# A change to a kernel

A Trainium2 kernel in Tile. Each change is traced through the code before it is run; then its result is given, and at the end why.

## The inputs

From the reference program:

~~~python
D_MODEL = 1024
BATCH = 1
SEQ = 2048
DEPTH = 1
D_MIX = D_MODEL
HEAD_DIM = 64
ATT_WIDTH = D_MIX // 2
N_Q_HEADS = ATT_WIDTH // HEAD_DIM
N_KV_HEADS = 2
Q_WIDTH = N_Q_HEADS * HEAD_DIM
KV_WIDTH = N_KV_HEADS * HEAD_DIM
HY_WIDTH = D_MIX - ATT_WIDTH
HY_ORDER = 2
IN_PROJ_WIDTH = Q_WIDTH + 2 * KV_WIDTH + (HY_ORDER + 1) * HY_WIDTH
D_FF = 4 * D_MODEL
GRID_W = 64
Q_BLOCK = 128
ROPE_THETA = 10000.0
SHORT_CONV = 3
FILTER_EMB = 33
FILTER_HIDDEN = 64
N_DIRS = 2
N_FILT = HY_ORDER * N_DIRS * HY_WIDTH
SHORT_DECAY_PCT = 0.3
LONG_DECAY_PCT = 1.5
DECAY_TARGET = 1e-2
EPS = 1e-6
kernel_name = 'hymba_attn_hyena_encoder'
~~~

The reference program's inputs, by name, type and shape:

~~~text
x: float32 [1, 2048, 1024]
norm1_g: float32 [1, 1024]
w_in: float32 [1, 1024, 2304]
q_norm_g: float32 [1, 64]
k_norm_g: float32 [1, 64]
hy_conv_w: float32 [1, 3, 1536]
hy_conv_b: float32 [1, 1536]
filt_w1: float32 [1, 33, 64]
filt_b1: float32 [1, 64]
filt_w2: float32 [1, 64, 64]
filt_b2: float32 [1, 64]
filt_w3: float32 [1, 64, 64]
filt_b3: float32 [1, 64]
filt_w4: float32 [1, 64, 2048]
filt_freq: float32 [1, 64]
filt_deltas: float32 [1, 2048]
hy_skip_d: float32 [1, 2, 512]
attn_out_g: float32 [1, 512]
hy_out_g: float32 [1, 512]
w_out: float32 [1, 1024, 1024]
norm2_g: float32 [1, 1024]
w_mlp_in: float32 [1, 1024, 4096]
w_mlp_out: float32 [1, 4096, 1024]
final_g: float32 [1024]
~~~

## The kernel

This version passes the check below. Parts that the changes do not touch are left out, as marked.

~~~python
import math
from contextlib import ExitStack
from itertools import chain, islice
import numpy as np
import concourse.bass as bass
import concourse.tile as tile
from concourse import mybir
from concourse.masks import make_identity
F32 = mybir.dt.float32
F32R = mybir.dt.float32r
I32 = mybir.dt.int32
AF = mybir.ActivationFunctionType
ALU = mybir.AluOpType
AX = mybir.AxisListType
PSUM = bass.MemoryType.PSUM
DRAM = bass.MemoryType.DRAM
P = 128
SEQ = 2048
DM = 1024
NT = SEQ // P
ND = DM // P
HD = 64
NQ = 8
NKV = 2
G = NQ // NKV
QW = NQ * HD
HYW = 512
DFF = 4096
NF = DFF // 256
EPS = 1e-6
RSQRT_BITS = float(0x5F3759DF)
def f32(ap):
    return ap.bitcast(F32)
class Ctx:
    pass
def setup(tc, ctx, a):
    nc = tc.nc
    k = Ctx()
    k.nc, k.tc, k.a = nc, tc, a
    k.cpool = ctx.enter_context(tc.tile_pool(name="cpool", bufs=1))
    k.dram = ctx.enter_context(tc.tile_pool(name="dram", bufs=1, space=DRAM))
    k.ident = k.cpool.tile([P, P], F32, name="ident")
    make_identity(nc, k.ident)
    k.identr = k.cpool.tile([P, P], F32R, name="identr")
    nc.vector.tensor_copy(out=k.identr[:], in_=k.ident[:])
    k.norm = k.cpool.tile([P, 4], F32, name="norm")
    aligned(k.cpool, 64)
    k.q_d = k.dram.tile([NQ, P, SEQ], F32, name="q_d")
    k.k_d = k.dram.tile([NKV, 2, P, SEQ], F32, name="k_d")
    k.v_d = k.dram.tile([NT, P, NKV, HD], F32, name="v_d")
    k.aT_d = k.dram.tile([2, DM, SEQ], F32, name="aT_d")
    k.att_d = k.dram.tile([SEQ, QW], F32, name="att_d")
# ... lines 53 to 59 stand in the diff
    k.H_d = k.dram.tile([7, NF, 2, P, 512], F32, name="H_d")
    k.u_d = k.dram.tile([3 * HYW, SEQ], F32, name="u_d")
    return k
def aligned(pool, n):
    pool.tile([P, n // 4], F32, name="gap", bufs=1)
def sbuf(k, name, bufs=1, **kw):
    return k.tc.tile_pool(name=name, bufs=bufs, reuse_waits="tile", **kw)
class Banks:
    def __init__(self, k, name, single, double=()):
        self.bufs = {**dict(single), **dict(double)}
        self.double = dict(double)
        assert sum(self.bufs.values()) + sum(self.double.values()) <= 8
        self.cm = k.tc.tile_pool(name=name, bufs=1, space=PSUM, reuse_waits="tile")
    def __enter__(self):
        self.pool = self.cm.__enter__()
        return self
    def __exit__(self, *e):
        return self.cm.__exit__(*e)
    def get(self, tag, name, dtype=F32):
        shape = [P, 2, 512] if tag in self.double else [P, 512]
        return self.pool.tile(shape, dtype, name=name, tag=tag, bufs=self.bufs[tag])
def rstd_steps(k, pool, ssq, n, width, name, got):
    nc = k.nc
    y = pool.tile([P, width], F32, name=name + "y")
    r = pool.tile([P, width], F32, name=name, bufs=2)
    e = pool.tile([P, width], F32, name=name + "e")
    nc.vector.tensor_scalar(out=y[:], in0=ssq, scalar1=1.0 / n, scalar2=EPS, op0=ALU.mult, op1=ALU.add)
    yield
    nc.scalar.activation(out=e[:], in_=y[:], func=AF.Sqrt)
    yield
    nc.vector.reciprocal(out=r[:], in_=e[:])
    nc.vector.tensor_mul(out=e[:], in0=r[:], in1=r[:])
    nc.vector.scalar_tensor_tensor(out=e[:], in0=e[:], scalar=-0.5, in1=y[:], op0=ALU.mult, op1=ALU.mult)
    nc.vector.scalar_tensor_tensor(out=r[:], in0=e[:], scalar=1.5, in1=r[:], op0=ALU.add, op1=ALU.mult)
    got.append(r)
def rstd_from_root(*args):
    got = []
    pump(rstd_steps(*args, got), 3)
    return got[0]
def spaced(gen, n):
    for i, _ in enumerate(gen):
# ... lines 101 to 111 left out
def in_order(tc):
    e = mybir.EngineType
    return tc.manual_schedule(engines={e.PE, e.DVE, e.Activation, e.Pool})
def pump(gen, n=1):
    for _ in range(n):
        if gen is None or next(gen, "done") == "done":
            return
def mm3(k, out, l_hi, l_lo, r_hi, r_lo, start, stop):
    mm = k.nc.tensor.matmul
    mm(out, l_hi, r_hi, start=start, stop=False)
    mm(out, l_hi, r_lo, start=False, stop=False)
    mm(out, l_lo, r_hi, start=False, stop=stop)
XL, FL = 1, 3
def qkv_proj(k, pa, ps, side):
# ... lines 126 to 131 left out
    nc.scalar.dma_start(out=k.g1[:], in_=a["norm1_g"][0].rearrange("(d p) -> p d", p=P),
                        allow_slow_non_contiguous=True)
# ... lines 134 to 139 left out
    def load_w(c0, c1):
        for d in range(ND):
            raw = pa.tile([P, c1 - c0], F32, name=f"wraw{c0}", bufs=2)
# ... lines 143 to 150 left out
    def normed(t, xt):
        xs = pa.tile([P, DM], F32, name="xs", bufs=XL + 1)
        ssq = pa.tile([P, 1], F32, name="ssq")
        nc.scalar.activation(out=xs[:], in_=xt[:], func=AF.Square, accum_out=ssq[:])
        r = rstd_from_root(k, pa, ssq[:], DM, 1, "rstd")
        nc.scalar.mul(out=xs[:], in_=xt[:], mul=r[:])
        return xs
    def turned(t, xs):
        hi = pa.tile([P, ND, P], F32R, name="ah", bufs=2)
        lo = pa.tile([P, ND, P], F32R, name="al", bufs=2)
        for d0 in range(0, ND, 4):
            tp = ps.get("tp", "tp")
            for d in range(4):
                nc.tensor.transpose(tp[:, d * P:(d + 1) * P], xs[:, (d0 + d) * P:(d0 + d + 1) * P], k.ident[:])
            c = tp[:].rearrange("p (d t) -> p d t", t=P)
            nc.scalar.copy(out=hi[:, d0:d0 + 4], in_=c)
            nc.vector.tensor_sub(out=lo[:, d0:d0 + 4], in0=c, in1=f32(hi[:, d0:d0 + 4]))
        for i, part in enumerate((hi, lo)):
            nc.sync.dma_start(out=k.aT_d[i, :, t * P:(t + 1) * P].rearrange("(d p) t -> p d t", p=P), in_=f32(part[:]))
        return hi, lo
    def project(hi, lo, c0, cw):
        o = ps.get("qk", "qkv")
        for d in range(ND):
            mm3(k, o[:, :cw], hi[:, d], lo[:, d], wh[:, d, c0:c0 + cw], wl[:, d, c0:c0 + cw], d == 0, d == ND - 1)
        return o
    NH = NQ + NKV
    def taken(t, oq, okv):
        y = pa.tile([P, NH, HD], F32, name="y", bufs=2)
        nc.scalar.copy(out=y[:, :NQ], in_=oq[:].rearrange("p (h e) -> p h e", e=HD))
        nc.scalar.copy(out=y[:, NQ:], in_=okv[:, :P].rearrange("p (h e) -> p h e", e=HD))
        v = pa.tile([P, NKV, HD], F32, name="v")
        nc.scalar.copy(out=v[:], in_=okv[:, P:2 * P].rearrange("p (h e) -> p h e", e=HD))
        nc.sync.dma_start(out=k.v_d[t], in_=v[:])
        z = pa.tile([P, NH, HD], F32, name="z", bufs=2)
        nc.scalar.activation(out=z[:, :NQ], in_=oq[:].rearrange("p (h e) -> p h e", e=HD), func=AF.Square)
        nc.scalar.activation(out=z[:, NQ:], in_=okv[:, :P].rearrange("p (h e) -> p h e", e=HD), func=AF.Square)
        cs = pa.tile([P, 2, HD], F32, name="cs", bufs=2)
        nc.sync.dma_start(out=cs[:], in_=a["rope"][t * P:(t + 1) * P])
        for i, s in enumerate((slice(0, NQ), slice(NQ, NH))):
            n = s.stop - s.start
            nc.gpsimd.tensor_mul(out=y[:, s], in0=y[:, s], in1=qkg[:, i:i + 1].to_broadcast([P, n, HD]))
        w = pa.tile([P, NH, HD], F32, name="w", bufs=2)
        nc.gpsimd.tensor_mul(out=w[:], in0=y[:], in1=cs[:, 0:1].to_broadcast([P, NH, HD]))
        return y, z, w, cs
    def norm_rope(t, y, z, w, cs):
        ss = pa.tile([P, NH], F32, name="ss")
# ... lines 197 to 207 left out
        hl = pa.tile([P, NH, 2, HD], F32R, name="hl", bufs=FL)
        nc.scalar.copy(out=hl[:, :, 0], in_=w[:])
# ... lines 210 to 217 left out
    def finish(t, hl, kk, g):
        tp = ps.get("tq", "tq", F32R)
        for h in range(4):
            src = hl[:, 4 * g + h] if g < 2 else kk[:, h // 2, h % 2]
            nc.tensor.transpose(tp[:, h * P:(h + 1) * P], src.rearrange("p a e -> p (a e)"), k.identr[:])
        qs = pa.tile([P, 4, P], F32R, name="qs", bufs=3)
        nc.scalar.copy(out=qs[:], in_=f32(tp[:]).rearrange("p (h t) -> p h t", t=P))
        ts = slice(t * P, (t + 1) * P)
        if g < 2:
            dst = k.q_d[4 * g:4 * g + 4, :, ts].rearrange("h p t -> p h t")
# ... lines 228 to 230 left out
    xt, xs, aT, yz, hl = {}, {}, {}, {}, {}
# ... lines 232 to 269 left out
def u_proj(k, pu, ps):
# ... lines 271 to 273 left out
    H, NB = 512, 4
# ... lines 275 to 292 left out
        raw = pu.tile([P, ND, P], F32, name="uraw", bufs=2)
# ... lines 294 to 309 left out
    for _ in rest:
# ... lines 311 to 355 left out
def load_q(k, n):
# ... lines 357 to 359 left out
    src = k.q_d[kv * G:(kv + 1) * G, :, t * P:(t + 1) * P].rearrange("h p t -> p h t")
# ... lines 361 to 368 left out
def attention(k, a1, ps, side):
# ... lines 370 to 394 left out
        nc.scalar.copy(out=u.q2[HD:], in_=s[HD:].rearrange("p (h t) -> p h t", t=P))
    def weights(u, j):
# ... lines 397 to 430 left out
        nc.vector.reciprocal(out=r, in_=fv[:, :, HD])
# ... lines 432 to 450 left out
    total = NKV * NT * 16
    done = None
    due = 0.0
    pump(side, START)
    for step in range(-AHEAD, total + FIN + 1):
# ... lines 456 to 469 left out
        if len(hold) >= RUN + LAG or step >= total and hold:
            for x in hold[:RUN]:
                weighted(*x)
            if hold[RUN - 1][1] == 15:
                done, end = hold[0][0], step + FIN
            del hold[:RUN]
        if done and step >= end:
            finish(done)
            done = None
# ... lines 479 to 488 left out
FIN = 3
# ... lines 490 to 492 left out
NRAW = 4
def mix_weights(k, pool, part):
    nc, a = k.nc, k.a
    wo, raws = [], []
    for c in range(4):
        r0 = (4 * part + c) * P
        raw = pool.tile([P, DM], F32, name="oraw", tag="raw", bufs=NRAW)
        (nc.scalar if part else nc.sync).dma_start(out=raw[:], in_=a["w_out"][0, r0:r0 + P, :])
        raws.append(raw)
    yield
    for c, raw in enumerate(raws):
        g = k.go[:, 4 * part + c:4 * part + c + 1]
        hi, lo = (k.wa.tile([P, DM], F32R, name="wo", tag="op", bufs=NOP) for _ in range(2))
        nc.scalar.mul(out=hi[:], in_=raw[:], mul=g)
        nc.vector.scalar_tensor_tensor(out=lo[:], in0=raw[:], scalar=g, in1=f32(hi[:]),
                                       op0=ALU.mult, op1=ALU.subtract)
        wo.append((hi, lo))
        yield wo
def mix_setup(k, pool):
    nc, a = k.nc, k.a
    k.go = k.wa.tile([P, 8], F32, name="go")
    nc.scalar.dma_start(out=k.go[:, 0:4], in_=a["attn_out_g"][0].rearrange("(c p) -> p c", p=P),
                        allow_slow_non_contiguous=True)
# ... lines 516 to 524 stand in the diff
    hi = k.wa.tile([P, 4, P], F32R, name="oh", bufs=2)
    lo = k.wa.tile([P, 4, P], F32R, name="ol", bufs=2)
    k.nc.scalar.copy(out=hi[:], in_=src)
    k.nc.vector.tensor_sub(out=lo[:], in0=src, in1=f32(hi[:]))
    return hi, lo
def att_operands(k, ps, t, got):
    nc = k.nc
    ax = k.wa.tile([P, QW], F32, name="mx", bufs=2)
    nc.sync.dma_start(out=ax[:], in_=k.att_d[t * P:(t + 1) * P, :])
    yield
    yield
    sq = k.wa.tile([P, 4, P], F32, name="sq")
    ssq = k.wa.tile([P, 16], F32, name="assq", bufs=2)[:, :1]
    nc.scalar.activation(out=sq[:].rearrange("p c t -> p (c t)"), in_=ax[:], func=AF.Square, accum_out=ssq)
    tp = ps.get("s", "at")
    for c in range(4):
        nc.tensor.transpose(tp[:, c * P:(c + 1) * P], ax[:, c * P:(c + 1) * P], k.ident[:])
# ... lines 542 to 558 stand in the diff
    for c in range(4):
        mm3(k, d[:], hi[:, c], lo[:, c], wo[c][0][:, js], wo[c][1][:, js], c == 0, c == 3)
        yield
    k.nc.vector.scalar_tensor_tensor(out=h, in0=d[:], scalar=r[:], in1=h, op0=ALU.mult, op1=ALU.add)
def att_part(k, pool, ps, ts):
    nc, x = k.nc, k.a["x"][0]
    ops = []
    yield from att_operands(k, ps, ts[0], ops)
    for i, t in enumerate(ts):
        nxt = []
        steps = att_operands(k, ps, ts[i + 1], nxt) if i + 1 < len(ts) else iter(())
        for j in range(2):
            at = slice(t * P, (t + 1) * P), slice(j * 512, (j + 1) * 512)
            h = pool.tile([P, 512], F32, name="h", bufs=HB)
            nc.sync.dma_start(out=h[:], in_=x[at])
            for _ in project(k, ps, j, h[:], k.wo0, *ops):
                pump(steps)
                yield
            nc.sync.dma_start(out=k.h_d[at], in_=h[:])
        ops = nxt
CYCLE = (5, 1), (1, 0), (2, 0), (3, 1), (6, 0), (4, 1), (7, 0)
USES = 1, 2, 6, 7, 5, 3, 4
def products(n):
    return [(i - back, p) for i in range(n + 1) for p, back in CYCLE if 0 <= i - back < n]
def left_sums(engine, s1, s2, s3, s4, a11, a12, a21, a22):
    engine.tensor_add(out=s1, in0=a21, in1=a22)
    engine.tensor_sub(out=s2, in0=s1, in1=a11)
    engine.tensor_sub(out=s3, in0=a11, in1=a21)
    engine.tensor_sub(out=s4, in0=a12, in1=s2)
def right_sums(engine, t1, t2, t3, b11, b12, b22):
    engine.tensor_sub(out=t1, in0=b12, in1=b11)
# ... lines 590 to 663 stand in the diff
    nc, a = k.nc, k.a
    NB = 2 * DFF // 256
    raws, sums, ops, blk = {}, {}, {}, {}
    k.mi = None
    def load(n):
        raws[n] = []
        for i in range(2):
            raw = mo.tile([P, ND, P], F32, name="w1raw", tag="raw", bufs=NRAW)
            f0 = n % (NB // 2) * 256 + i * P
            nc.sync.dma_start(out=raw[:], in_=a["w_mlp_in"][0, :, f0:f0 + P].rearrange("(d p) f -> p d f", p=P))
            raws[n].append(raw)
    def prepare(n, p):
        if p == 1:
            if n == 0:
                load(1)
            q = {f"{r + 1}{c + 1}": raws[n][r][:, 4 * c:4 * c + 4] for r in range(2) for c in range(2)}
            sums[n] = {1: q["11"], 2: q["12"], 4: q["22"], 0: q}
        if p == 6:
            t = [k.mi.tile([P, 4, P], F32, name=f"ws{i}", bufs=1 + (i == 3))[:] for i in range(4)]
            q = sums[n][0]
            left_sums(nc.gpsimd if n else nc.vector, *t, q["11"], q["12"], q["21"], q["22"])
            sums[n].update({3: t[3], 5: t[0], 6: t[1], 7: t[2]})
        op = k.wa.tile([P, 2, 4, P], F32R, name="wop", tag="op", bufs=NOP)
        nc.scalar.copy(out=op[:, 0], in_=sums[n][p])
        nc.vector.tensor_sub(out=op[:, 1], in0=sums[n][p], in1=f32(op[:, 0]))
        ops[n, p] = op
        if p == 4 and n + 2 < NB:
            load(n + 2)
    def right(p):
        j = M_SLOT[p]
        nc.sync.dma_start(out=f32(k.ml[j][:]), in_=k.mo_d[j])
        nc.scalar.copy(out=k.mh[j][:], in_=f32(k.ml[j][:]))
        nc.vector.tensor_sub(out=k.ml[j][:], in0=f32(k.ml[j][:]), in1=f32(k.mh[j][:]))
    def tile(name, bufs):
        return k.mi.tile([P, 512], F32, name=name, bufs=bufs)
    def extra(name, tag, bufs):
        return k.wa.tile([P, 512], F32, name=name, tag=tag, bufs=bufs)
    def add(x, u, name="r", bufs=4, t=None):
# ... lines 702 to 704 left out
    def keep(n, p, t):
        half, f = n // (NB // 2), n % (NB // 2)
        nc.sync.dma_start(out=k.H_d[p - 1, f, half], in_=t[:])
    def square(t, vector):
        if vector:
            nc.vector.scalar_tensor_tensor(out=t[:], in0=t[:], scalar=0.0, in1=t[:], op0=ALU.max, op1=ALU.mult)
# ... lines 711 to 773 left out
def mlp_out(k, pool, ps):
# ... lines 775 to 781 left out
    held = {"o": [pool.tile([P, DM], F32, name="o", bufs=4)], "wr": [], "ah": [], "x": [], "bh": [], "ar": []}
    def get(name, shape, bufs, dtype=F32):
        if held[name]:
            return held[name].pop()
        return pool.tile(shape, dtype, name=name, bufs=bufs)
# ... lines 787 to 797 left out
        held[name] = [new()]
# ... lines 799 to 801 left out
        held[name] = [new()]
    x1, x2, hraw, wraw, hops, wops, last = {}, {}, {}, {}, {}, {}, {}
    def load_w(t, r, c, f, queue=nc.sync):
        queue.dma_start(out=t[:], in_=w_out[r, f, :, c * 512:(c + 1) * 512])
        return t
    def load(i):
        p, f = steps[i]
        queue = nc.sync if i else nc.scalar
        hraw[i] = t = raw_h()
        if p == 3:
            t0, kh = f // 2, f % 2
            src = k.H_d[p - 1, 8 * kh:8 * kh + 8, t0 // 4, :, t0 % 4 * P:(t0 % 4 + 1) * P]
            nc.sync.dma_start(out=t[:].rearrange("p (f e) -> p f e", e=P), in_=src.rearrange("f p e -> p f e"))
        else:
            queue.dma_start(out=t[:].rearrange("p (g e) -> p g e", g=2), in_=k.H_d[p - 1, f].rearrange("g p e -> p g e"))
        if p == 1:
            x1[f] = load_w(kept(), 0, 0, f, queue)
        elif p == 6:
            x2[f] = load_w(kept(), 1, 1, f)
            wraw[i] = load_w(raw_w(), 0, 1, f)
        elif p == 4:
            load_w(x2[f], 1, 0, f)
        elif p == 5:
            wraw[i] = load_w(raw_w(), 0, 0, f), load_w(raw_w(), 0, 1, f)
            last[f] = [load_w(raw_w(), 1, 1, f)]
    def split_w(out, src):
        nc.scalar.copy(out=out[0], in_=src)
        nc.vector.tensor_sub(out=out[1], in0=src, in1=f32(out[0]))
    def prepare(i):
        p, f = steps[i]
        raw = hraw.pop(i)
# ... lines 833 to 838 left out
        if p in (1, 7, 2):
            src = (x1 if p == 1 else x2)[f]
        elif p == 6:
            nc.gpsimd.tensor_sub(out=x2[f][:], in0=x2[f][:], in1=wraw.pop(i)[:])
            nc.gpsimd.tensor_add(out=x1[f][:], in0=x1[f][:], in1=x2[f][:])
            src = x1[f]
        elif p == 4:
            src = raw_w()
            nc.gpsimd.tensor_sub(out=src[:], in0=x2[f][:], in1=x1[f][:])
        else:
            b11, src = wraw.pop(i)
# ... lines 850 to 865 left out
    def done(p, t, y):
# ... lines 867 to 869 left out
        if p == 1:
            if t % 2 == 0:
                pair = get("o", [P, DM], 4)
# ... lines 873 to 875 left out
        elif p in (6, 7):
# ... lines 877 to 883 left out
    def final(s, t):
        h = hs[s, t]
        o = get("o", [P, DM], 4)
        ssq = pool.tile([P, 1], F32, name="fs", bufs=2)
# ... lines 888 to 989 left out
def filter_taps(k, f1, ps):
# ... lines 991 to 997 left out
        nc.scalar.copy(out=w4h[:, c], in_=w4[:])
        nc.vector.tensor_sub(out=w4l[:, c], in0=w4[:], in1=f32(w4h[:, c]))
    dl = f1.tile([P, 16], F32, name="dl")
    nc.sync.dma_start(out=dl[:], in_=a["filt_deltas"][0].rearrange("(c p) -> p c", p=P),
                      allow_slow_non_contiguous=True)
# ... lines 1003 to 1006 left out
    first = f1.tile([P, 2, 4], F32, name="first")
    skip = f1.tile([P, 2, 4], F32, name="skip")
    nc.sync.dma_start(out=skip[:], in_=a["hy_skip_d"][0].rearrange("o (c p) -> p o c", p=P),
                      allow_slow_non_contiguous=True)
    for b in range(4):
        s = slice(b * 512, (b + 1) * 512)
        for i in range(2):
            tr = f1.tile([P, 512], F32, name="tr", bufs=2)
            nc.sync.dma_start(out=tr[:], in_=a["trow"][i:i + 1, s].to_broadcast([P, 512]))
            for o in range(2):
                for ct in range(4):
                    ci = o * 8 + i * 4 + ct
                    cs = slice(ct * P, (ct + 1) * P)
                    ex = f1.tile([P, 512], F32, name="ex", bufs=2)
                    nc.scalar.activation(out=ex[:], in_=tr[:], func=AF.Exp, scale=dn[:, ci:ci + 1])
                    d = ps.get("u", "ft")
                    for part, w in enumerate((w4h, w4l)):
                        nc.tensor.matmul(d[:], w[:, o * 2 + i, cs], k.hc[:, i, s], start=part == 0, stop=part == 1)
                    tp = f1.tile([P, 512], F32, name="taps", bufs=3)
                    nc.vector.tensor_mul(out=tp[:], in0=d[:], in1=ex[:])
                    if i == 1 and b == 0:
                        nc.vector.memset(tp[:, 0:1], 0.0)
                    if i == 0 and b == 0:
                        nc.vector.tensor_copy(out=first[:, o, ct:ct + 1], in_=tp[:, 0:1])
                    nc.sync.dma_start(out=k.taps_d[o, cs, i * SEQ + b * 512:i * SEQ + (b + 1) * 512], in_=tp[:])
                    nc.scalar.activation(out=ex[:], in_=tp[:], func=AF.Abs,
                                         accum_out=ab[:, o, ct, 4 * i + b:4 * i + b + 1])
                    yield
    total = f1.tile([P, 2, 4], F32, name="total")
    nc.vector.tensor_reduce(out=total[:], in_=ab[:], axis=AX.X, op=ALU.add)
    nc.vector.tensor_mul(out=skip[:], in0=skip[:], in1=total[:])
    nc.vector.tensor_add(out=first[:], in0=first[:], in1=skip[:])
    for o in range(2):
        nc.sync.dma_start(out=k.taps_d[o, :, 0:1].rearrange("(c p) t -> p c t", p=P), in_=first[:, o].unsqueeze(2),
# ... lines 1041 to 1046 stand in the diff
EDGES = 0, 16
class Tables:
    def __init__(self, k, pool, half):
        self.k, self.pool, self.half = k, pool, half
        self.keys = [*EDGES, *range(1, 16)]
        self.ready = {}
        for _ in EDGES:
            self.ahead()
    def ahead(self):
        if not self.keys:
            return
        nc, half, k1 = self.k.nc, self.half, self.keys.pop(0)
        if k1 in EDGES:
            t = self.pool.tile([P, 2, P], F32, name=f"te{half}", bufs=2)
            nc.sync.dma_start(out=t[:], in_=self.k.a["dft_edges"][half, k1 // 16])
        else:
            t = self.pool.tile([P, 1, P], F32, name=f"tw{half}", bufs=TB)
            nc.sync.dma_start(out=t[:, 0], in_=self.k.a["dft_turns"][half, k1 - 1])
        self.ready[k1] = t
def blocks(ap):
    return ap.rearrange("c t -> (c t)").rearrange("(g p m) -> p g m", p=P, m=P)
class Feed:
    def __init__(self, k, name, table, src, engines, bufs, wait=0):
        self.k, self.engines = k, engines
        self.xb, self.eb = bufs
        self.pool = sbuf(k, name, side="right")
        self.mem = self.pool.__enter__()
        self.table = self.mem.tile([P, table.shape[1]], F32, name="table")
        k.nc.sync.dma_start(out=self.table[:], in_=table)
        self.src = [(blocks(v), gb) for v in src for gb in range(v.shape[0] * v.shape[1] // (4 * P * P))]
        self.limit = len(self.src) - wait
# ... lines 1078 to 1080 left out
    def fill(self, fold=True):
        more = True
        while more:
            more = False
            if self.loaded < self.limit and self.loaded - self.folded < self.xb:
                view, gb = self.src[self.loaded]
# ... lines 1087 to 1095 left out
    def fold(self, x):
        engine = self.engines[self.folded % len(self.engines)](self.k.nc)
        e = self.mem.tile([P, 4, P], F32, name="e", bufs=self.eb)
        back = x[:][:, :, ::-1][:, :, :HF]
        engine.tensor_add(out=e[:, :, :HF], in0=x[:, :, :HF], in1=back)
        engine.tensor_sub(out=e[:, :, HF:], in0=x[:, :, :HF], in1=back)
        return e
    def get(self):
        self.fill()
        self.used += 1
        return self.e.pop(0)
    def close(self):
        self.pool.__exit__(None, None, None)
def unload(k, A, s, n):
    nc = k.nc
    to = A[:, 4 * n:4 * n + 4]
    dst = to.rearrange("p g (k r c) -> p (g k) r c", r=2, c=4)
    src = s[:].rearrange("p (k r c) -> p k r c", r=2, c=4)
    copy, scale = ((nc.scalar.copy, nc.scalar.mul), (nc.vector.tensor_copy, nc.vector.tensor_scalar_mul))[n % 2]
# ... lines 1115 to 1119 left out
def fwd_dft(k, ps, tables, Af, j):
    res = []
    for i, k1 in enumerate(EDGES if j == 0 else (j,)):
        t = tables.ready.pop(k1)
        d = ps.get("x", "X")
# ... lines 1125 to 1127 left out
        res.append((k1, d))
    return res
def taps_ahead(k, ps):
    with sbuf(k, "ft", side="right") as ft:
        yield from filter_taps(k, ft, ps)
    k.feed = Feed(k, "tx", k.a["dft_taps"], [k.taps_d[0], k.taps_d[1]], FOLD, FEED_F)
def filter_dft(k, g1, ps, side):
    nc, a = k.nc, k.a
    A = g1.tile([P, P, P], F32, name="A")[:]
# ... lines 1137 to 1139 left out
    for o in range(2):
        tables = Tables(k, g1, 0)
        for gb in range(32):
            s = ps.get("s", "fs")
            e = k.feed.get()
            for g in range(4):
                nc.tensor.matmul(s[:, g * P:(g + 1) * P], e[:, g], k.feed.table[:], start=True, stop=True)
            unload(k, A, s, gb)
            if o == 0 and 8 <= gb < 16 and gb % 2:
                k.wo0 = next(k.weights)
            if o == 0 and gb >= 24:
                pump(side)
        if o == 0:
# ... lines 1153 to 1159 stand in the diff
            for k1, d in fwd_dft(k, ps, tables, Af, j):
                f = g1.tile([P, 2, HYW], F32, name="F", bufs=3)
                nc.scalar.mul(out=f[:], in_=d[:], mul=rot[:, k1, 0:1])
                for ri in range(2):
                    nc.vector.scalar_tensor_tensor(out=f[:, ri], in0=d[:, 1 - ri], scalar=rot[:, k1, 1 + ri:2 + ri],
                                                   in1=f[:, ri], op0=ALU.mult, op1=ALU.add)
                nc.sync.dma_start(out=k.F_d[o, k1], in_=f[:])
            pump(side, PUMP_F[1])
def vec(nc):
    return nc.vector
# ... lines 1170 to 1183 stand in the diff
        if gb == 8:
            fwd, inv = (Tables(k, c1, half) for half in range(2))
        e = k.feed.get()
        for b in range(2):
            s = ps.get("s", "cs")
            for g in range(2):
                nc.tensor.matmul(s[:, g * 256:(g + 1) * 256], e[:, 2 * b + g], k.feed.table[:], start=True, stop=True)
            unload(k, A, s, 2 * gb + b)
    k.feed.fill()
    def product(k1, d):
        F = c1.tile([P, 2, HYW], F32, name="F", bufs=FB)
        y = F[:]
        nc.sync.dma_start(out=y, in_=k.F_d[o, k1])
        t2 = c1.tile([P, 2, HYW], F32, name="t2", bufs=2)
# ... lines 1198 to 1205 left out
    def put(f, s):
        nc.scalar.copy(out=Af[:, f], in_=s[:].rearrange("p (g c) -> p g c", c=4))
    def inverse(j, ys):
        for i, k1 in enumerate(EDGES if j == 0 else (j,)):
            t, y = inv.ready.pop(k1), ys[i]
            if j == 0:
                s = ps.get("s", "b")
# ... lines 1213 to 1215 left out
                continue
            for ri in range(2):
                s = ps.get("s", "b")
# ... lines 1219 to 1221 left out
    pump(side, PUMP_C[0])
    for j in range(16):
# ... lines 1224 to 1227 left out
        hold.append((j, [product_sums(*x) for x in got]))
        if len(hold) > 2:
            inverse(*hold.pop(0))
        pump(side, PUMP_C[1])
    while hold:
        inv.ahead()
        inverse(*hold.pop(0))
        pump(side, PUMP_C[2])
    def turned(gb):
        b = c1.tile([P, 2, 512], F32, name="b", bufs=2)
        for half in range(2):
            tp = ps.get("s", "bt")
            for g in range(4):
                nc.tensor.transpose(tp[:, g * P:(g + 1) * P], A[:, (4 * gb + g) * 2 + half], k.ident[:])
            nc.scalar.copy(out=b[:, half], in_=tp[:])
# ... lines 1243 to 1270 stand in the diff
    return p, q
def filter_features():
    f = np.float32
    t = np.linspace(0.0, 1.0, SEQ, dtype=f)
    bands = 16
    w = (f(2.0 * math.pi) * np.arange(SEQ, dtype=f) / f(SEQ)).astype(f)
    ang = (w[:, None] * np.linspace(1e-4, bands - 1, bands, dtype=f)[None, :]).astype(f)
    z = np.concatenate([t[:, None], np.cos(ang), -np.sin(ang)], axis=-1).astype(f)
    p, q = filter_positions()
    return (np.ascontiguousarray(np.concatenate([z[p].T, z[q].T], axis=0)),
            np.ascontiguousarray(np.stack([t[p], t[q]])))
# ... lines 1282 to 1284 left out
def dft_tables():
# ... lines 1286 to 1300 left out
    for half in range(2):
# ... lines 1302 to 1308 left out
    at = (np.arange(HF) - 63.5)[:, None]
    turns = np.zeros((2, 15, P, P))
    edges = np.zeros((2, 2, P, 2, P))
    for f in range(17):
        cs, sn = np.cos(at * ang[f]), np.sin(at * ang[f])
# ... lines 1314 to 1324 left out
def rope_table():
    row = np.repeat(np.arange(SEQ // 64, dtype=np.float32), 64)
    col = np.tile(np.arange(64, dtype=np.float32), SEQ // 64)
    half = HD // 2
    inv = np.float32(10000.0) ** (-np.arange(0, half, 2, dtype=np.float32) / np.float32(half))
    inv = inv.astype(np.float32)
    t = np.zeros((SEQ, 2, HD), np.float32)
    for i, pos in enumerate((row, col)):
# ... lines 1333 to 1345 left out
          "attn_out_g", "hy_out_g", "w_out", "norm2_g", "w_mlp_in", "w_mlp_out", "final_g"]
def encoder_layer(tc, a):
    with ExitStack() as ctx:
        k = setup(tc, ctx, a)
        with sbuf(k, "hid") as hid, sbuf(k, "early") as k.early:
            k.hc = hid.tile([P, 2, SEQ], F32R, name="hc")
            with sbuf(k, "p1", 2) as p1, sbuf(k, "f1") as f1:
                with Banks(k, "ps1", {"tp": 2, "qk": 3, "tq": 2, "fl": 1}) as ps:
                    qkv_proj(k, p1, ps, filter_hidden(k, f1, ps))
            with sbuf(k, "at") as at, sbuf(k, "up") as up:
                with Banks(k, "ps2", {"st": 2, "sc": 3, "o": 1, "u": 2}) as ps:
# ... lines 1357 to 1376 stand in the diff
            mlp_out(k, out, ps)
def kernel(**inputs):
    import concourse.bacc as bacc
    from concourse.bass_utils import run_bass_kernel_spmd
    nc = bacc.Bacc("TRN2", target_bir_lowering=False, num_devices=1)
    arrays, a = {}, {}
    given = {n: np.ascontiguousarray(inputs[n]) for n in INPUTS}
    given.update(constants())
    for name, v in given.items():
        arrays[f"in_{name}"] = v
        a[name] = nc.dram_tensor(f"in_{name}", v.shape, mybir.dt.from_np(v.dtype), kind="ExternalInput").ap()
    a["out"] = nc.dram_tensor("out", (1, SEQ, DM), F32, kind="ExternalOutput").ap()
# ... lines 1389 to 1392 left out
~~~

## The check

Each version is built for the chip and then run in the instruction-level simulator with its race detector on. The run must end, and the outputs must be finite and agree with the reference within bounds. A version can fail by a data race, a semaphore race, a deadlock, NaN or inf, wrong values, a read of memory that it has not written, or a refusal by the build. The simulator fills memory that was never written with NaN and refuses most reads of bytes that still belong to an earlier tile. Tile gives a tile its slot at its first write; tiles of one tag take their slots in the order in which the code first writes them, while other ready work may be reordered; a deadlock over slots is found when the kernel is built.

## Change 1, to the kernel above

~~~diff
--- before.py
+++ after.py
@@ -53,7 +53,9 @@
     k.h_d = k.dram.tile([SEQ, DM], F32, name="h_d")
     k.taps_d = k.dram.tile([2, HYW, 2 * SEQ], F32, name="taps_d")
     k.F_d = k.dram.tile([2, 17, P, 2, HYW], F32, name="F_d")
-    k.z_d = [k.dram.tile([HYW, SEQ], F32, name=f"z_d{i}") for i in range(2)]
+    k.z_d = k.dram.tile([HYW, SEQ], F32, name="z_d")
+    k.zp_d = k.dram.tile([2, HYW, SEQ], F32, name="zp_d")
+    k.n2_d = k.dram.tile([HYW], F32, name="n2_d")
     k.uw_d = k.dram.tile([3 * HYW // P, P, 2, ND, P], F32, name="uw_d")
     k.h2_d = k.dram.tile([SEQ, DM], F32, name="h2_d")
     k.mo_d = k.dram.tile([7, P, 4, 512], F32, name="mo_d")
@@ -516,9 +518,8 @@
     nc.scalar.dma_start(out=k.go[:, 4:8], in_=a["hy_out_g"][0].rearrange("(c p) -> p c", p=P),
                         allow_slow_non_contiguous=True)
     nc.vector.tensor_mul(out=k.go[:, 4:8], in0=k.go[:, 4:8], in1=k.norm[:])
-    k.norm2 = k.wa.tile([P, 4], F32, name="norm2")
-    aligned(k.wa, 64)
-    nc.vector.tensor_mul(out=k.norm2[:], in0=k.norm[:], in1=k.norm[:])
+    k.hssq = k.wa.tile([P, NT], F32, name="hssq")
+    aligned(k.wa, 32)
     k.weights = mix_weights(k, pool, 0)
     next(k.weights)
 def operand_parts(k, src):
@@ -542,17 +543,18 @@
     yield
     got.extend(operand_parts(k, tp[:].rearrange("p (c t) -> p c t", t=P)))
     yield from rstd_steps(k, k.wa, ssq, QW, 1, "ar", got)
-def hy_operands(k, ps, t):
-    nc = k.nc
-    hx = k.wa.tile([P, 4, P], F32, name="mx", bufs=2)
-    nc.sync.dma_start(out=hx[:], in_=k.z_d[1][:, t * P:(t + 1) * P].rearrange("(c p) t -> p c t", p=P))
-    sq = k.wa.tile([P, 4, P], F32, name="sq")
-    nc.scalar.activation(out=sq[:], in_=hx[:], func=AF.Square)
-    sp = ps.get("s", "ss")
-    for c in range(4):
-        nc.tensor.matmul(sp[:, 0:1], sq[:, c], k.norm2[:, c:c + 1], start=c == 0, stop=c == 3)
-    r = rstd_from_root(k, k.wa, sp[:, 0:1], QW, 1, "ar")
-    return (*operand_parts(k, hx[:]), r)
+def hy_load(k, n, t):
+    first = n < 2
+    parts = []
+    for i in range(2):
+        name = "mx" if n % 3 == 2 else ("oh", "ol")[i]
+        p = k.wa.tile([P, 4, P], F32R, name=name, bufs=2)
+        src = k.zp_d[i, :, t * P:(t + 1) * P].rearrange("(c p) t -> p c t", p=P)
+        for c in range(4 if first else 1):
+            cs = slice(c, c + 1) if first else slice(0, 4)
+            k.nc.sync.dma_start(out=f32(p[:, cs]), in_=src[:, cs])
+        parts.append(p)
+    return parts
 def project(k, ps, j, h, wo, hi, lo, r):
     d = ps.get("s", "op")
     js = slice(j * 512, (j + 1) * 512)
@@ -590,74 +592,139 @@
     engine.tensor_sub(out=t2, in0=b22, in1=t1)
     engine.tensor_sub(out=t3, in0=b22, in1=b12)
 M_SLOT = {1: 0, 2: 1, 3: 3, 4: 6, 5: 4, 6: 5, 7: 2}
-def mix(k, mo, pool, ps, side, mlp):
+def mix(k, mo, pool, ps, wo, mlp):
     nc, a = k.nc, k.a
     g2 = pool.tile([P, ND], F32, name="g2", bufs=1)
     nc.scalar.dma_start(out=g2[:], in_=a["norm2_g"][0].rearrange("(d p) -> p d", p=P), allow_slow_non_contiguous=True)
     k.mh, k.ml = ([mo.tile([P, 4, 512], F32R, name=f"m{part}{i}", bufs=1) for i in range(7)] for part in "hl")
     order = [(half, i, s) for half in range(2) for i in range(4) for s in range(2)]
     tiles = [8 * half + 4 * s + i for half, i, s in order]
-    weights = mix_weights(k, mo, 1)
-    next(weights)
-    pump(side, 10 ** 6)
-    hx = hy_operands(k, ps, tiles[0])
-    *_, wo = weights
-    def normed(h):
-        m = mo.tile([P, DM], F32, name="m", tag="raw", bufs=NRAW)
-        ssq = pool.tile([P, 1], F32, name="r2s", bufs=2)
-        nc.scalar.activation(out=m[:], in_=h[:], func=AF.Square, accum_out=ssq[:])
-        r2 = rstd_from_root(k, pool, ssq[:], DM, 1, "r2")
-        nc.vector.tensor_scalar_mul(out=m[:], in0=h[:], scalar1=r2[:])
-        return m
-    def turn(half, i, s, m):
+    hr, = k.hr
+    def load(n):
+        u = Ctx()
+        u.n, u.t, u.order = n, tiles[n], order[n]
+        u.parts = hy_load(k, n, u.t)
+        u.h = pool.tile([P, DM], F32, name="h", bufs=3)
+        nc.sync.dma_start(out=u.h[:], in_=k.h_d[u.t * P:(u.t + 1) * P, :])
+        u.d = None
+        return u
+    def products(u, j, cs):
+        if u.d is None:
+            u.d = [ps.get("s", "op") for _ in range(2)]
+        js = slice(j * 512, (j + 1) * 512)
+        for c in cs:
+            mm3(k, u.d[j][:], u.parts[0][:, c], u.parts[1][:, c], wo[c][0][:, js], wo[c][1][:, js], c == 0, c == 3)
+    def added(u, j):
+        js = slice(j * 512, (j + 1) * 512)
+        nc.vector.scalar_tensor_tensor(out=u.h[:, js], in0=u.d[j][:], scalar=hr[:, u.t:u.t + 1], in1=u.h[:, js],
+                                       op0=ALU.mult, op1=ALU.add)
+    def squared(u, j):
+        if j == 0:
+            u.m = mo.tile([P, DM], F32, name="m", tag="raw", bufs=NRAW)
+            u.ssq = pool.tile([P, 2], F32, name="r2s", bufs=2)
+        js = slice(j * 512, (j + 1) * 512)
+        nc.scalar.activation(out=u.m[:, js], in_=u.h[:, js], func=AF.Square, scale=DM ** -0.5,
+                             accum_out=u.ssq[:, j:j + 1])
+    def normed(u):
+        nc.sync.dma_start(out=k.h2_d[u.t * P:(u.t + 1) * P, :], in_=u.h[:])
+        y, r, e = (pool.tile([P, 1], F32, name=f"r2{x}", bufs=2) for x in "yre")
+        nc.vector.tensor_scalar(out=y[:], in0=u.ssq[:, 0:1], scalar1=u.ssq[:, 1:2], scalar2=EPS,
+                                op0=ALU.add, op1=ALU.add)
+        nc.scalar.activation(out=e[:], in_=y[:], func=AF.Sqrt)
+        nc.vector.reciprocal(out=r[:], in_=e[:])
+        nc.vector.tensor_mul(out=e[:], in0=r[:], in1=r[:])
+        nc.vector.scalar_tensor_tensor(out=e[:], in0=e[:], scalar=-0.5, in1=y[:], op0=ALU.mult, op1=ALU.mult)
+        nc.vector.scalar_tensor_tensor(out=r[:], in0=e[:], scalar=1.5, in1=r[:], op0=ALU.add, op1=ALU.mult)
+        for j in range(2):
+            js = slice(j * 512, (j + 1) * 512)
+            nc.vector.tensor_scalar_mul(out=u.m[:, js], in0=u.h[:, js], scalar1=r[:])
+    def turned(u):
+        u.tp = ps.get("x", "mt")
+        for c in range(2):
+            for d in range(4):
+                nc.tensor.transpose(u.tp[:, c, d * P:(d + 1) * P], u.m[:, (4 * c + d) * P:(4 * c + d + 1) * P],
+                                    k.ident[:])
+    def taken(u):
+        half, i, s = u.order
         if s == 0:
             k.sa = pool.tile([P, 2, 4, P], F32, name="sa", bufs=2)
         else:
             k.sb = pool.tile([P, 5, 4, P], F32, name="sb", bufs=1)
         b = k.sb if s else k.sa
         for c in range(2):
-            tp = ps.get("s", "mt")
             for d in range(4):
-                nc.tensor.transpose(tp[:, d * P:(d + 1) * P], m[:, (4 * c + d) * P:(4 * c + d + 1) * P], k.ident[:])
-            for d in range(4):
-                nc.scalar.mul(out=b[:, c, d], in_=tp[:, d * P:(d + 1) * P], mul=g2[:, 4 * c + d:4 * c + d + 1])
+                nc.scalar.mul(out=b[:, c, d], in_=u.tp[:, c, d * P:(d + 1) * P], mul=g2[:, 4 * c + d:4 * c + d + 1])
         if s:
-            sa, sb = k.sa, k.sb
-            engine = nc.gpsimd if half and i == 3 else nc.vector
-            right_sums(engine, sb[:, 2], sb[:, 3], sb[:, 0], sa[:, 0], sb[:, 0], sb[:, 1])
-            engine.tensor_sub(out=sb[:, 4], in0=sa[:, 1], in1=sb[:, 3])
-            return half, slice(i * P, (i + 1) * P), [sa[:, 0], sa[:, 1]] + [sb[:, j] for j in range(5)]
-    def keep(half, cs, ops):
-        for j, x in enumerate(ops):
+            sums(half, i, k.sa, k.sb)
+    def sums(half, i, sa, sb):
+        cs = slice(i * P, (i + 1) * P)
+        ops = [sa[:, 0], sa[:, 1], sb[:, 0], sb[:, 1], sb[:, 2], sb[:, 3], sb[:, 4]]
+        engine = nc.gpsimd if half and i == 3 else nc.vector
+        def keep(j):
             if half:
-                nc.sync.dma_start(out=k.mo_d[j, :, :, cs], in_=x)
-                continue
-            nc.scalar.copy(out=k.mh[j][:, :, cs], in_=x)
-            (nc.gpsimd if j in MIX_POOL else nc.vector).tensor_sub(out=k.ml[j][:, :, cs], in0=x,
+                nc.sync.dma_start(out=k.mo_d[j, :, :, cs], in_=ops[j])
+                return
+            nc.scalar.copy(out=k.mh[j][:, :, cs], in_=ops[j])
+            (nc.gpsimd if j in MIX_POOL else nc.vector).tensor_sub(out=k.ml[j][:, :, cs], in0=ops[j],
                                                                    in1=f32(k.mh[j][:, :, cs]))
-    late, done = [], None
-    for n, t in enumerate(tiles):
-        h = pool.tile([P, DM], F32, name="h", bufs=2)
-        nc.sync.dma_start(out=h[:], in_=k.h_d[t * P:(t + 1) * P, :])
+        jobs.append(lambda: engine.tensor_sub(out=sb[:, 2], in0=sb[:, 0], in1=sa[:, 0]))
+        jobs.append(lambda: engine.tensor_sub(out=sb[:, 3], in0=sb[:, 1], in1=sb[:, 2]))
+        jobs.append(lambda: engine.tensor_sub(out=sb[:, 0], in0=sb[:, 1], in1=sb[:, 0]))
+        jobs.append(lambda: engine.tensor_sub(out=sb[:, 4], in0=sa[:, 1], in1=sb[:, 3]))
+        for j in (4, 0, 5, 1, 6, 2, 3):
+            jobs.append(lambda j=j: keep(j))
+    def work(n):
+        for _ in range(min(n, len(jobs))):
+            jobs.pop(0)()
+    jobs = []
+    queue = [load(0), load(1)]
+    old = older = None
+    for n in range(NT):
+        u = queue.pop(0)
+        if n + 2 < NT:
+            queue.append(load(n + 2))
         if n == NT - 2:
             next(mlp)
-        cur = hx
-        if n + 1 < NT:
-            hx = hy_operands(k, ps, tiles[n + 1])
-        for j in range(2):
-            pump(project(k, ps, j, h[:, j * 512:(j + 1) * 512], wo, *cur), 10)
-        nc.sync.dma_start(out=k.h2_d[t * P:(t + 1) * P, :], in_=h[:])
-        due, done = done, None
-        if len(late) == ML:
-            done = turn(*late.pop(0))
-        late.append((*order[n], normed(h)))
-        if due:
-            keep(*due)
+        if n == 0:
+            v = queue[0]
+            for w in (u, v):
+                for j in range(2):
+                    products(w, j, (0, 1, 2))
+            for j in range(2):
+                products(u, j, (3,))
+        elif n == 1:
+            for j in range(2):
+                products(u, j, (3,))
+        elif n < NT - 1:
+            for j in range(2):
+                products(u, j, range(4))
+        else:
+            for c in range(4):
+                for j in range(2):
+                    products(u, j, (c,))
+        if old:
+            added(old, 1)
+            squared(old, 1)
+            work(1)
+            normed(old)
+            if older:
+                taken(older)
+            turned(old)
+        if n < NT - 1:
+            added(u, 0)
+            squared(u, 0)
+            work(5)
+        older, old = old, u
     next(mlp)
-    for x in late:
-        done = turn(*x)
-    keep(*done)
-ML = 1
+    for j in range(2):
+        added(old, j)
+        squared(old, j)
+    normed(old)
+    taken(older)
+    work(99)
+    turned(old)
+    taken(old)
+    work(99)
 MIX_POOL = 4, 5, 6
 LEAD = 5
 def mlp_in(k, mo, ps):
@@ -1041,6 +1108,8 @@
                           allow_slow_non_contiguous=True)
     nc.vector.tensor_mul(out=k.norm[:], in0=total[:, 0], in1=total[:, 1])
     nc.vector.reciprocal(out=k.norm[:], in_=k.norm[:])
+    nc.vector.tensor_mul(out=total[:, 0], in0=k.norm[:], in1=k.norm[:])
+    nc.sync.dma_start(out=k.n2_d.rearrange("(c p) -> p c", p=P), in_=total[:, 0], allow_slow_non_contiguous=True)
 TB = 3
 FEED_F, FEED_C, HB = (6, 5), (3, 4), 3
 HF = P // 2
@@ -1153,7 +1222,7 @@
             k.feed.fill()
         else:
             k.feed.close()
-            k.feed = Feed(k, "ux", a["dft_data"], [k.u_d[0:HYW], k.z_d[0]], (gps,), FEED_C, 16)
+            k.feed = Feed(k, "ux", a["dft_data"], [k.u_d[0:HYW], k.z_d], (gps,), FEED_C, 16)
         pump(side, PUMP_F[0])
         for j in range(16):
             tables.ahead()
@@ -1170,14 +1239,28 @@
 def gps(nc):
     return nc.gpsimd
 FOLD = gps, vec, gps, gps
-PUMP_F = 6, 1
+PUMP_F = 6, 2
 FB = 6
 FOLD_C = 8
-PUMP_C = 4, 1, 3, 0
+PUMP_C = 4, 1, 3, 1
+def hy_sums(k, cz):
+    nc = k.nc
+    n2 = cz.tile([P, HYW // 8], F32, name="n2")
+    src = k.n2_d.rearrange("(g c) -> c g", c=8)
+    for c in range(8):
+        nc.scalar.dma_start(out=n2[c * NT:(c + 1) * NT], in_=src[c:c + 1].to_broadcast([NT, HYW // 8]),
+                            allow_slow_non_contiguous=True)
+    mask = cz.tile([P, NT], F32, name="mask")
+    nc.vector.tensor_reduce(out=mask[:], in_=k.ident[:].rearrange("p (c j) -> p j c", j=NT), axis=AX.X, op=ALU.add)
+    sel = cz.tile([P, HYW // 8, NT], F32, name="sel")
+    nc.vector.tensor_mul(out=sel[:], in0=mask[:].unsqueeze(1).to_broadcast([P, HYW // 8, NT]),
+                         in1=n2[:].unsqueeze(2).to_broadcast([P, HYW // 8, NT]))
+    nc.vector.memset(k.hssq[:], 0.0)
+    return sel
 def conv(k, o, c1, ps, side):
     nc, a = k.nc, k.a
     gate = blocks(k.u_d[(o + 1) * HYW:(o + 2) * HYW])
-    dst = blocks(k.z_d[o])
+    dst = [blocks(k.zp_d[i]) for i in range(2)] if o else [blocks(k.z_d)]
     A = c1.tile([P, P, P], F32, name="A")[:]
     Af = by_freq(A)
     for gb in range(16):
@@ -1243,28 +1326,62 @@
         return b[:].rearrange("p h (g q m) -> p h q g m", q=2, m=HF)
     d4 = c1.tile([P, 2, 2, P], F32, name="d4")
     nc.sync.dma_start(out=d4[:], in_=a["idft"])
+    if o:
+        k.feed.close()
+        cz_pool = sbuf(k, "cz", side="right")
+        cz = cz_pool.__enter__()
+        sel = hy_sums(k, cz)
+        weights = mix_weights(k, cz, 1)
+        next(weights)
+    squares = []
+    def ssq_add(to, gb, z2):
+        for g in range(4):
+            nc.tensor.matmul(to[:, :NT], z2[:, g], sel[:, 4 * gb + g], start=g == 0, stop=g == 3)
+        nc.vector.tensor_add(out=k.hssq[:], in0=to[:, :NT], in1=k.hssq[:])
     nxt = turned(0)
     for gb in range(16):
         cur = nxt
         if gb < 15:
             nxt = turned(gb + 1)
-        pump(side, PUMP_C[3] * (gb % 2))
+        if o and gb < 11:
+            pump(side, 10 ** 6 if gb == 10 else PUMP_C[3])
         both = c1.tile([P, 2, HYW], F32, name="both", tag="F", bufs=FB)
         gx, y = (both[:, i].rearrange("p (g m) -> p g m", m=P) for i in range(2))
         nc.sync.dma_start(out=gx, in_=gate[:, 4 * gb:4 * gb + 4])
-        yo = ps.get("x", "yo")[:, 0].rearrange("p (q g m) -> p q g m", q=2, m=HF)
+        pair = ps.get("x", "yo")
+        yo = pair[:, 0].rearrange("p (q g m) -> p q g m", q=2, m=HF)
         for q in range(2):
             for half in range(2):
                 nc.tensor.matmul(yo[:, q], d4[:, q, half], cur[:, half, q], start=half == 0, stop=half == 1)
+        if len(squares) > 1:
+            ssq_add(pair[:, 1], *squares.pop(0))
         odd = c1.tile([P, 2, HYW], F32, name="odd", tag="t2", bufs=2)[:, 0, :4 * HF].rearrange("p (g m) -> p g m", m=HF)
         nc.scalar.copy(out=odd, in_=yo[:, 1])
         nc.vector.tensor_add(out=y[:, :, :HF], in0=yo[:, 0], in1=odd)
         nc.vector.tensor_sub(out=y[:, :, ::-1][:, :, :HF], in0=yo[:, 0], in1=odd)
         nc.gpsimd.tensor_mul(out=gx, in0=y, in1=gx)
-        nc.sync.dma_start(out=dst[:, 4 * gb:4 * gb + 4], in_=gx)
         if o == 0:
+            nc.sync.dma_start(out=dst[0][:, 4 * gb:4 * gb + 4], in_=gx)
             k.feed.limit += 1
             k.feed.fill(gb >= FOLD_C)
+            continue
+        nc.scalar.activation(out=y, in_=gx, func=AF.Square)
+        squares.append((gb, y))
+        hl = cz.tile([P, 2, 4, P], F32R, name="zp", bufs=2)
+        nc.gpsimd.tensor_copy(out=hl[:, 0], in_=gx)
+        nc.vector.tensor_sub(out=hl[:, 1], in0=gx, in1=f32(hl[:, 0]))
+        for i in range(2):
+            nc.sync.dma_start(out=dst[i][:, 4 * gb:4 * gb + 4], in_=f32(hl[:, i]))
+        if gb > 10:
+            k.wo1 = next(weights, None) or k.wo1
+    if not o:
+        return
+    pair = ps.get("x", "yo")
+    for i, x in enumerate(squares):
+        ssq_add(pair[:, i], *x)
+    k.hr = []
+    pump(rstd_steps(k, k.wa, k.hssq[:], QW, NT, "hr", k.hr), 3)
+    cz_pool.__exit__(None, None, None)
 def filter_positions():
     p = np.arange(SEQ)
     q = (SEQ - p) % SEQ
@@ -1357,20 +1474,20 @@
                     taps = taps_ahead(k, ps)
                     attention(k, at, ps, chain(islice(spaced(taps, 1), 16), mixed(taps, MA, u_proj(k, up, ps), MB)))
         with sbuf(k, "wa") as k.wa:
-            with sbuf(k, "hp") as hp, Banks(k, "ps3", {"s": 4}, {"x": 2}) as ps:
-                side = att_part(k, hp, ps, list(range(NT)))
-                with sbuf(k, "fd") as fd:
-                    mix_setup(k, fd)
-                    with in_order(tc):
-                        filter_dft(k, fd, ps, side)
-                with sbuf(k, "cv") as cv, in_order(tc):
-                    conv(k, 0, cv, ps, side)
-                    conv(k, 1, cv, ps, side)
-                k.feed.close()
+            with Banks(k, "ps3", {"s": 4}, {"x": 2}) as ps:
+                with sbuf(k, "hp") as hp:
+                    side = att_part(k, hp, ps, list(range(NT)))
+                    with sbuf(k, "fd") as fd:
+                        mix_setup(k, fd)
+                        with in_order(tc):
+                            filter_dft(k, fd, ps, side)
+                    with sbuf(k, "cv") as cv, in_order(tc):
+                        conv(k, 0, cv, ps, side)
+                        conv(k, 1, cv, ps, side)
                 with sbuf(k, "mo") as mo:
                     mlp = mlp_in(k, mo, ps)
-                    with sbuf(k, "mx") as mx:
-                        mix(k, mo, mx, ps, side, mlp)
+                    with sbuf(k, "mx") as mx, in_order(tc):
+                        mix(k, mo, mx, ps, k.wo1, mlp)
                     with sbuf(k, "mi") as k.mi:
                         pump(mlp)
         with sbuf(k, "out") as out, Banks(k, "ps5", {"y": 8}) as ps:
~~~

### Trace

1. Hunks in order.
- setup: `z_d` becomes one tile; new DRAM `zp_d` [2,512,2048] and `n2_d` [512].
- mix_setup: `norm2` is dropped, `hssq` [128,16] is added in `k.wa`.
- `hy_operands` becomes `hy_load`, with tags `mx`, `oh`, `ol`, 2 slots each.
- `mix` is rewritten: `h` bufs 3, `m` under tag `raw`, PSUM tags `s` and `x`, and a job list. `next(mlp)` stays at n = 14 and after the loop.
- filter_taps: `k.norm` is squared into `total[:, 0]`, which is stored to `n2_d`.
- Feed: `k.z_d` replaces `k.z_d[0]`. Pump counts change.
- conv: pool `cz`, tiles `n2`, `mask`, `sel`, `zp`; column sums go in `pair[:, 1]`; the hi/lo store, weights and `k.hr` move here.
- encoder_layer: `hp` closes before `mo`; `mix` runs under `in_order`.

2. Weights of the square sum. `blocks` gives 16384 elements per g, which is 8 channels of 2048, so partition = 16·c + t. `src = k.n2_d.rearrange("(g c) -> c g", c=8)` fills partitions 16c..16c+15 with the value for channel 8g+c. `mask` sums the identity over c, giving 1 where p mod 16 = j. The product for g is therefore out[m, t] = Σ z²·norm². `n2_d` is written as "(c p) -> p c", which is `norm`'s layout. `rstd_steps` divides by QW = 512. The values agree.

3. Who writes `hssq` first? `nc.vector.memset(k.hssq[:], 0.0)` in `hy_sums` runs before the loop. At gb = 2 the first pop adds gb 0; at gb = 15 gb 13 is added; the tail adds 14 and 15. All 16 are counted. Three pumps exhaust `rstd_steps`, so `hr, = k.hr` unpacks one tile.

4. PSUM. 4 + 2·2 = 8 banks. `pair[:, 1]` is the second bank of the pair, so its `start` clear cannot touch `yo` in the first: the Trainium skill's PSUM page limits that clear to one bank. Operands are fp32 [128,128] and [128,16] in SBUF. GpSimd touches only SBUF (`gx`, `hl`).

5. `F` slots: 6. A `y` lives two trips beyond its own, so three or four tiles are live. This holds.

6. Weights of part 1. At gb = 10 `pump(side, 10 ** 6)` drains the attention part, the last reader of `wo0`. At gb 11..14 `next(weights, None)` prepares the four chunks, and at 15 it returns None so `or k.wo1` keeps the list. `NOP` is not printed, but no new overlap with `wo0` arises.

7. `hy_load` slots. n = 0 and 1 use both slots of `oh`/`ol`, and n = 2 uses both `mx` slots. `load(3)` in trip 1 reuses n = 0's, whose last products are in trip 0. `load(5)` in trip 3 reuses n = 2's, read in trip 2. `load(15)` in trip 13 reuses n = 12's. All readers precede in code. The stored parts were already rounded by writes into F32R `zp`.

8. `s` banks in `mix`. Trip 0 takes 4 (u0, u1). Trip 2 needs u0's, released by `added(u, 0)` in trip 0 and `added(old, 1)` in trip 1. The same pattern holds to trip 15. For `x`, `taken(older)` precedes `turned(old)`, so two slots suffice.

9. Jobs. A `taken` with s = 1 appends 4 + 7 = 11. Then come `work(5)`, `work(1)`, `work(5)`, making 11 before the next s = 1 tile is written to single-slot `sb`. The tail runs `work(99)` before `taken(old)` of u15. The sums equal `right_sums`, with `sb[:, 0]` overwritten after its last read as b12. Closed.

10. Tag `raw` in `mo`, NRAW = 4, under in-order engines. `m` of tile n is first written in `squared(u, 0)`. For n < 15 that is in trip n; for n = 15 it falls after the loop, because `if n < NT - 1` skips it. The second `next(mlp)` now stands before this write. In the earlier code `normed(h)` of the last tile was written in trip 15, before that `next(mlp)`.

11. The first `next(mlp)` is at trip 14. If it loads block 0, two `w1raw` tiles a, b are written. It can hardly load block 1 too, since four w1 tiles would leave m14 no slot even in the passing code. Order of first writes: m13, a, b, m14, then the second `next(mlp)`, then m15. Release of m13 is `turned(u13)` in trip 14; release of m14 is `turned(u14)` in trip 15.

12. What does the second `next(mlp)` write? Its body is in the omitted lines. The printed pieces narrow it: a single later `pump(mlp)` finishes the generator. `k.mi` is None until after `mix`, so only `prepare(0, 1)` and `prepare(0, 2)` can run early, as p = 6 calls `k.mi.tile`. `prepare(0, 1)` carries `if n == 0: load(1)`. If that is the second segment, it first-writes c and d.

13. Count then: four slots, with a and b live, and c and d taking those of m13 and m14. m15 needs a fifth. Raw a is last read in `prepare(0, 6)`, through `left_sums`; b, at least as late; c and d later. All need `k.mi`, opened after `mix`, hence after m15's Square in code. On in-order ACT the Square waits for a slot whose release stands behind it. The old order differed: m15 already held its slot, only DMA d waited for its transpose, and that could proceed.

14. Remaining places. Closing the feed at the start of conv 1's tail follows its last `get`. `cz` needs 256 + 64 + 4096 + 16384 + 8192 = 28992 B against the feed's roughly 15 KiB; the total with `cv`, `hp` and `wa` cannot be formed. `h` with 3 slots: `load(n + 2)` reuses n − 1's, whose h2 store and final read are in `normed(old)` later in trip n. Only the DMA waits, and `added(u, 0)` of n + 2 comes two trips later, so no cycle forms.

15. Weighing. Arithmetic, banks and the other tags close. The moved first write of m15 behind the second `next(mlp)` gives a slot cycle, certain on every schedule if that segment prepares (0, 1). That rests on an omitted body which the printed constraints strongly suggest. The forecast is a deadlock found at the build. If the segment writes no `raw` tile, a pass is likely.

Verdict before the run: it deadlocks (chance of passing: 36 in 100).

### Result

The version deadlocked.

~~~text
DeadlockException: Deadlock detected!
Tile m_17180 (needed by I-17182, InstActivation from kernel.py::626) is waiting for a slot of tag 'raw' of pool 'mo' (bufs=4); all of that tag's slots are held by w1raw_17013, w1raw_17015, w1raw_17143, w1raw_17145.
If the tiles on a line above must be live at the same time, raise bufs= for their tag or give some of them another tag.
  line 1506, in kernel: with tile.TileContext(nc) as tc:
~~~

## Trying a fix

Steps 10 to 13 found this: m_17180 is the last tile's m, and w1raw_17013, w1raw_17015, w1raw_17143, w1raw_17145 are a, b, c, d on bufs=4. The second `next(mlp)` must follow that m's first write; placed after `turned(old)`, it also follows its last reader.

~~~diff
--- before.py
+++ after.py
@@ -716,5 +716,4 @@
             work(5)
         older, old = old, u
-    next(mlp)
     for j in range(2):
         added(old, j)
@@ -724,4 +723,5 @@
     work(99)
     turned(old)
+    next(mlp)
     taken(old)
     work(99)
~~~

The last m takes the slot of m13, then c and d take those of m14 and m15, whose transposes now all stand earlier. The readers of `wo` and the `s` banks are also past. No count or space total grows. What remains is the omitted body of the second segment, and a data race or wrong value in the new code that the deadlock hid. A pass is likelier than not. Chance of passing: 76 in 100.

The patched version passed the check.

The pass confirms that the placing of the second `next(mlp)` set off the deadlock, and the patch cures it; the patched version was not run on a chip. All that the second `next(mlp)` traces now stands behind the last transposes in code order. "must follow" is too strong as a general rule, since a larger `NRAW` would also supply a fifth slot where SBUF has room for it. Which `prepare` calls that segment makes stays unprinted.

## Why change 1 failed

The deciding rule, from the check's statement, is that a tile gets its slot at its first write and that tiles of one tag are first written in code order. A wait for a slot is safe only if the release does not itself wait for the waiting write, whether through the order of an engine, through data or through the space of a pool. Before the change, `normed(h)` wrote the last `m` in trip 15, ahead of the second `next(mlp)`; there only a block 1 load had to wait.

On a chip. The build stops while the instructions are being ordered, so no program exists and nothing reaches a chip.

The trace in hindsight. The forecast was right. Step 13 decided it, on the first-write order set out in steps 10 to 12. Recounted: `cz` takes 256 + 64 + 4096 + 16384 + 8192 = 28992 B; the job count 5 + 1 + 5 = 11 holds; `load(15)` does reuse the slots of n = 12.

Steps 11 to 13 rested on the left-out body of `mlp_in`. The message settles the slot count by naming four `w1raw` holders, and the patched version, which only moves the second `next(mlp)`, shows that this call brings the second pair. The line `if n == 0: load(1)` remains its likely source. Step 13 names the in-order ACT engine alone, but the last read of a is in `left_sums`, which runs on `nc.vector` for block 0, and the later `pump(mlp)` stands outside `in_order`. Whether engine order or the space that `mi` takes over after `mx` holds that read back is not shown by the message or the printed lines. The unprinted `NOP` in step 6 and the space total in step 14 raised no failure in the patched version. No second fault showed.

To carry over. When a change moves a tile's first write past a generator step that allocates from the same tag, list the first writes in code order against `bufs`, and check that a slot comes free for each write from a holder whose readers do not wait for that write, through engine order, data or pool space.
